# A change to a kernel

A Trainium2 kernel in Tile. Each change is traced through the code before it is run; then its result is given, and at the end why.

## The inputs

From the reference program:

~~~python
D_MODEL = 1024
BATCH = 1
SEQ = 256
DEPTH = 2
CHUNK = 64
Q_BLOCK = 128
PLE_DIM = 256
D_FF = 2816
CONV_DIM = 512
CONV_GROUPS = 8
CONV_K = 3
N_HEADS = 8
NOPE_DIM = 128
ROPE_DIM = 64
V_DIM = 128
Q_LORA = 384
KV_LORA = 256
ROPE_THETA = 10000.0
EPS = 1e-6
QK_DIM = NOPE_DIM + ROPE_DIM
ATTN_SCALE = QK_DIM ** -0.5
IN_SPLITS = (CONV_DIM, CONV_DIM, CONV_DIM, Q_LORA, KV_LORA, ROPE_DIM, D_MODEL, D_MODEL)
IN_COLS = sum(IN_SPLITS)
GLA_HEADS = 4
GLA_DK = D_MODEL // 2 // GLA_HEADS
GLA_DV = D_MODEL // GLA_HEADS
GLA_GATE_RANK = 16
GLA_TAU = 16.0
GLA_CHUNK = 64
NSA_HEADS = 16
NSA_GROUPS = 4
NSA_HPG = NSA_HEADS // NSA_GROUPS
NSA_HEAD_DIM = D_MODEL // NSA_HEADS
CMP_BLOCK = 32
CMP_STRIDE = 16
CMP_HIDDEN = 256
SLC_BLOCK = 64
SLC_TOP_N = 16
WINDOW = 512
ROPE_THETA_2 = 500000.0
ROT_DIM = NSA_HEAD_DIM // 4
N_EXPERTS = 16
N_EXPERT_GROUPS = 4
EXPERTS_PER_GROUP = N_EXPERTS // N_EXPERT_GROUPS
TOP_K = 2
D_FF_EXPERT = D_MODEL // 4
DN_ALPHA = (2 * DEPTH) ** 0.25
def setup_inputs(seed=0):
    out = dict(first_inputs(seed))
    for name, value in second_inputs(seed + 1).items():
        if name != "x":
            out[name + "_2"] = value
    return out
def setup_inputs(seed=0):
    import zlib
    import numpy as np
    out = dict(_drawn_inputs(seed))
    spreads = {}
    factors = {'nsa_cmp_pe_2': 2.721}
    for name, (base, spread) in spreads.items():
        noise = np.random.default_rng([zlib.crc32(name.encode()), seed]).standard_normal(out[name].shape)
        drawn = base * np.exp(spread * noise) if base else spread * noise
        out[name] = __import__('jax').numpy.asarray(drawn.astype(out[name].dtype))
    for name, factor in factors.items():
        out[name] = (out[name] * factor).astype(out[name].dtype)
    return out
~~~

## The kernel

This version passes the check below. Parts that the changes do not touch are left out, as marked.

~~~python
import math
from contextlib import ExitStack
import numpy as np
import concourse.bass as bass
import concourse.tile as tile
from concourse import mybir
from concourse._compat import with_exitstack
F32 = mybir.dt.float32
F32R = mybir.dt.float32r
I32 = mybir.dt.int32
AF = mybir.ActivationFunctionType
ALU = mybir.AluOpType
AX = mybir.AxisListType
P = 128
S = 256
D = 1024
DFF = 2816
NEG = -1e30
EPS = 1e-6
LN_EPS = 1e-5
ATTN_SCALE = 192 ** -0.5
# ... lines 22 to 27 stand in the diff
    cols, at = [], {}
    def put(name, a):
        a = np.asarray(a, np.float32).reshape(a.shape[0], -1)
        full = np.zeros((P, a.shape[1]), np.float32)
        full[:a.shape[0]] = a
        at[name] = (sum(c.shape[1] for c in cols), a.shape[1])
        cols.append(full)
    i = np.arange(P)
    put("ident", np.eye(P))
# ... lines 37 to 46 left out
    same = i[None, :] // 64 == i[:, None] // 64
# ... lines 48 to 52 left out
    inv2 = np.power(f32(500000.0), -np.arange(8, dtype=f32) * f32(2.0 / 16)).astype(f32)
    def tab(pos):
        ang = pos.astype(f32)[..., None] * inv2
        return np.cos(ang).astype(f32), np.sin(ang).astype(f32)
    c, s = tab(i[:, None] + P * np.arange(2)[None, :])
    put("nsa_cos", c)
    put("nsa_sin", s)
    c, s = tab(np.tile(np.arange(16) * 16 + 31, 4))
    put("cmp_cos", c)
# ... lines 62 to 67 stand in the diff
    _CONST["at"] = at
    return _CONST["arr"], _CONST["at"]
def dram(ap, offset, dims):
    return bass.AP(tensor=ap.tensor, offset=ap.offset + offset, ap=[list(d) for d in dims])
class Piece:
    def __init__(self, hi, lo, kk, cols):
        self.hi, self.lo, self.kk, self.cols = hi, lo, kk, cols
class Stream:
# ... lines 76 to 80 left out
    def add(self, key, kk, cols, parts, split=True):
        assert kk * cols <= WP, (key, kk, cols)
        self.specs.append((key, kk, cols, parts, split))
    def _load(self):
        key, kk, cols, parts, split = self.specs[self.ld]
        raw = self.raw_pool.tile([P, WP], F32, name="raw", tag="raw")
        for c0, width, src in parts:
            dst = raw[:, :kk * cols].rearrange("p (k c) -> p k c", k=kk)[:, :, c0:c0 + width]
# ... lines 89 to 91 left out
    def _split(self):
        key, kk, cols, parts, split = self.specs[self.sp]
        raw = self.raws.pop(self.sp)
        n = kk * cols
        if split:
            hi = self.hi_pool.tile([P, WP], F32R, name="hi", tag="hi")
            self.nc.scalar.activation(hi[:, :n], raw[:, :n], AF.Copy)
            lo = self.lo_pool.tile([P, WP], F32R, name="lo", tag="lo")
# ... lines 100 to 117 left out
class Rows:
# ... lines 119 to 123 left out
    def hi(self, k):
        p, j = self.idx[k]
        return p.hi[:, j, :]
    def lo(self, k):
        p, j = self.idx[k]
        return p.lo[:, j, :]
@with_exitstack
def kernel_body(ctx: ExitStack, tc: tile.TileContext, a, out, at, dbg=None):
# ... lines 132 to 139 left out
    nat = pool("nat", 2)
    gains = pool("gains", 2)
    work = pool("work", 2)
    def phase(name):
        return tc.tile_pool(name=name, bufs=2, reuse_waits="tile")
    sm = pool("sm", 6)
    psum = pool("psum", 2, space=bass.MemoryType.PSUM)
    def ps(tag, shape=(P, 512)):
        return psum.tile(list(shape), F32, name="ps_" + tag, tag=tag, bufs={"acc": 4, "mm": 2, "tp": 2}[tag])
    def b8(shape, dt=F32, name="b8"):
        return big.tile(shape, dt, name=name, tag="b8")
    def small(n, dt=F32, p=P):
        return sm.tile([p, n], dt, name=f"sm{n}", tag=f"sm{n}")
    st = Stream(nc, raw_pool, hi_pool, lo_pool, 11, 7)
    ncols = a["consts"].shape[1]
    const = cpool.tile([P, ncols], F32, name="const")
    def C(name):
        o, n = at[name]
        return const[:, o:o + n]
    ident = C("ident")
    mhalf = cpool.tile([P, 8], F32, name="mhalf")
    nc.vector.memset(mhalf, -0.5)
    ones = cpool.tile([1, P], F32, name="ones")
    nc.vector.memset(ones, 1.0)
# ... lines 164 to 166 left out
    def plan_cols(key, w, rows, c0, cols, kk=2):
        ld = w.shape[-1]
        nk = rows // P
        k = 0
        while k < nk:
# ... lines 172 to 185 stand in the diff
                                        [[2 * DFF, P], [P * 2 * DFF, 2], [1, 256]])) for j in range(2)]
        def dn(c, k):
            return [(0, D, dram(w_down, (c * 256 + k * P) * D, [[D, P], [P * D, 1], [1, D]]))]
        return gu, dn
    def moe_weights(wg, wu, wd):
        def gu(e, k):
            return [(256 * j, 256, dram(w, e * D * 256 + k * P * 256, [[256, P], [P * 256, 2], [1, 256]]))
                    for j, w in enumerate((wg, wu))]
        def dn(e, k):
            return [(0, D, dram(wd, e * 256 * D + k * P * D, [[D, P], [P * D, 1], [1, D]]))]
        return gu, dn
# ... lines 197 to 220 left out
    for n in range(2):
        plan_cols(f"gv{n}", w, D, 1024 + n * 512, 512)
    plan_cols("gr0", w, D, 2048, 528, 1)
    plan_cols("gq", w, D, 0, 512)
    plan_cols("gk", w, D, 512, 512)
    plan_cols("gr1", w, D, 2576, 512)
    for n in range(2):
# ... lines 228 to 234 stand in the diff
    plan_cols("nkw", w, D, 2048, 560, 1)
    plan_cols("nkc", w, D, 1024, 512)
    for n in range(2):
        plan_cols(f"nq{n}", w, D, n * 512, 512)
    for x in "kv":
        w1, w2 = a[f"nsa_w_cmp_{x}1_2"][0], a[f"nsa_w_cmp_{x}2_2"][0]
        for j in range(4):
            st.add("c1" + x, 4, 256, [(0, 256, dram(w1, j * 4 * P * 256, [[256, P], [P * 256, 4], [1, 256]]))], False)
        st.add("c2" + x, 2, 64, [(0, 64, dram(w2, 0, [[64, P], [P * 64, 2], [1, 64]]))], False)
# ... lines 244 to 246 left out
    def rows(key, n):
        return Rows([st.take(key) for _ in range(n)])
    def mm3(o, lh, ll, rh, rl, first, last):
        nc.tensor.matmul(o, lhsT=lh, rhs=rh, start=first, stop=False)
        nc.tensor.matmul(o, lhsT=lh, rhs=rl, start=False, stop=False)
        nc.tensor.matmul(o, lhsT=ll, rhs=rh, start=False, stop=last)
    def tok(x, k, t):
        return x[:, k, t * P:(t + 1) * P]
    def unit(o, xT, w, t, c0=0, cols=512):
# ... lines 256 to 259 left out
    def unit_T(o, xT, w, c0, ap=None):
        n = len(w)
        for k in range(n):
# ... lines 263 to 265 left out
            xh, xl = xT[0][:, k, :], xT[1][:, k, :]
# ... lines 267 to 269 left out
    def split_out(hi, lo, src):
        nc.scalar.activation(hi, src, AF.Copy)
        nc.vector.tensor_sub(lo, src, hi.bitcast(F32))
    def new_T(nk=8):
        return b8([P, nk, S], F32R, "xTh"), b8([P, nk, S], F32R, "xTl")
    def to_T(x, xT, t, k0, nk):
        for k in range(0, nk, 4):
            n = min(4, nk - k)
            p = ps("tp")
            for j in range(n):
                nc.tensor.transpose(p[:, j * P:(j + 1) * P], x[:, (k + j) * P:(k + j + 1) * P], ident)
            src = p[:, :n * P].rearrange("p (k c) -> p k c", k=n)
            split_out(xT[0][:, k0 + k:k0 + k + n, t * P:(t + 1) * P],
                      xT[1][:, k0 + k:k0 + k + n, t * P:(t + 1) * P], src)
    def bcast(src, n, tag="gain"):
# ... lines 285 to 295 left out
        nc.scalar.activation(y, x, AF.Square, accum_out=ss)
# ... lines 297 to 299 left out
        y = nat.tile([P, D], F32, name="hn", tag="hn")
        rms(h[:, t, :], gain, D, y)
        to_T(y, xT, t, 0, 8)
    def ffn(fp, key, xT, nch, finish, gate=None, after=None):
        acc = [[ps("acc") for n in range(2)] for t in range(2)]
        wgu, wdn, act, actT = {}, {}, {}, {}
        def gu(c, t):
            if t == 0:
                wgu[c] = rows(key + "gu", 4)
            p = ps("mm")
            unit(p, xT, wgu[c], t)
            sg = fp.tile([P, 256], F32, name="sg", tag="sg", bufs=3)
            nc.scalar.activation(sg, p[:, :256], AF.Silu)
            x = fp.tile([P, 256], F32, name="act", tag="act", bufs=3)
            if gate is None:
                nc.vector.tensor_mul(x, sg, p[:, 256:])
            else:
                nc.vector.scalar_tensor_tensor(x, p[:, 256:], gate(c, t), sg, op0=ALU.mult, op1=ALU.mult)
            act[c, t] = x
        def tr(c, t):
            if t == 0:
                actT[c] = (fp.tile([P, 2, S], F32R, name="aTh", tag="aTh"),
                           fp.tile([P, 2, S], F32R, name="aTl", tag="aTl"))
            to_T(act.pop((c, t)), actT[c], t, 0, 2)
        def down(c, t):
            if c not in wdn:
                wdn[c] = rows(key + "dn", 2)
            for n in range(2):
                for k in range(2):
                    mm3(acc[t][n], tok(actT[c][0], k, t), tok(actT[c][1], k, t),
                        wdn[c].hi(k)[:, n * 512:(n + 1) * 512], wdn[c].lo(k)[:, n * 512:(n + 1) * 512],
                        c == 0 and k == 0, c == nch - 1 and k == 1)
        units = [(c, t) for c in range(nch) for t in range(2)]
        for i, u in enumerate(units):
            gu(*u)
            if i >= 1:
                tr(*units[i - 1])
            if i == len(units) - 1:
                break
            if i >= 2:
                down(*units[i - 2])
        down(*units[-3]) if nch > 1 else None
        down(*units[-2])
        finish(0, acc[0])
        tr(*units[-1])
# ... lines 345 to 350 stand in the diff
    for t in range(2):
        nc.scalar.dma_start(h[:, t, :], dram(a["x"], t * P * D, [[D, P], [1, D]]))
    gain0 = bcast(a["ffn1_norm"][0], D)
    nc.scalar.dma_start(const, a["consts"])
    pos_i = res.tile([P, 2], I32, name="pos_i")
    nc.gpsimd.dma_start(pos_i, dram(a["positions"], 0, [[1, P], [P, 2]]))
    st.pump()
    xT = new_T()
# ... lines 359 to 372 left out
        for shift, dst in ((0.0, rope_s), (0.25, rope_c)):
# ... lines 374 to 389 left out
    p = ps("tp")
    nc.tensor.transpose(p[:, :24], cw_n, ident[:24, :24])
    nc.vector.tensor_copy(convw, p[:, :24])
    def rope(wp, dst, x, cos, sin, G, half):
# ... lines 394 to 401 left out
        nc.vector.tensor_add(dst[:, :, 1, :], A[:np_, :, 1, :], B[:np_, :, 0, :])
    def half_update(t, acc):
        for n in range(2):
            hh = h[:, t, n * 512:(n + 1) * 512]
            nc.vector.scalar_tensor_tensor(hh, acc[n], 0.5, hh, op0=ALU.mult, op1=ALU.add)
    def then_norm(gain, xT):
        def finish(t, acc):
            half_update(t, acc)
            norm_T(gain, t, xT)
# ... lines 411 to 416 stand in the diff
            qcT = (ma.tile([P, 3, S], F32R, name="qcTh", tag="qcTh", bufs=1),
                   ma.tile([P, 3, S], F32R, name="qcTl", tag="qcTl", bufs=1))
            kvT = (ma.tile([P, 2, S], F32R, name="kvTh", tag="kvTh", bufs=1),
                   ma.tile([P, 2, S], F32R, name="kvTl", tag="kvTl", bufs=1))
            krT = mp.tile([P, S], F32, name="krT", tag="krT", bufs=1)
            for t in range(2):
                p1, p2 = ps("acc"), ps("acc")
                unit(p1[:, :384], uT, w, t, 0, 384)
                unit(p2[:, :320], uT, w, t, 384, 320)
                y = nat.tile([P, D], F32, name="hn", tag="hn")
                rms(p1[:, :384], qg, 384, y[:, :384])
                to_T(y[:, :384], qcT, t, 0, 3)
                rms(p2[:, :256], kg, 256, y[:, 384:640])
                to_T(y[:, 384:640], kvT, t, 0, 2)
                kr = y[:, 640:768].rearrange("p (g c) -> p g c", g=2)
                nc.scalar.activation(kr, p2[:, None, 256:320].to_broadcast([P, 2, 64]), AF.Copy)
                kr4 = kr.rearrange("p g (x c) -> p g x c", x=2)
                rope(ma, kr4, kr4, rope_c[:, t, :], rope_s[:, t, :], 2, 32)
# ... lines 435 to 440 stand in the diff
            for m in range(0, 4, 2):
                p = ps("acc")
                for j in range(2):
                    unit_T(p[:, j * S:(j + 1) * S], uT, w, (m + j) * P)
                nc.scalar.activation(cT[:, m:m + 2, :], p.rearrange("p (m s) -> p m s", m=2), AF.Copy)
            w = rows(f"mB{i}2", 4)
            for m in range(0, 4, 2):
                p = ps("acc")
# ... lines 449 to 452 left out
            for m in range(4):
                cw = lambda j: convw[:, i * 12 + j * 4 + m:i * 12 + j * 4 + m + 1]
                nc.vector.tensor_scalar(y[:, m, :], z[:, m, :], cw(2), None, op0=ALU.mult)
                for j in (1, 0):
                    d = 2 - j
                    nc.vector.scalar_tensor_tensor(y[:, m, d:], z[:, m, :S - d], cw(j), y[:, m, d:],
                                                   op0=ALU.mult, op1=ALU.add)
            byT2 = b8([P, 2, 4, S], F32R, "byT")
            byT = (byT2[:, 0], byT2[:, 1])
            w = rows(f"mB{i}0", 4)
            for m in range(0, 4, 2):
                p = ps("acc")
                for j in range(2):
# ... lines 466 to 471 stand in the diff
                w = rows(f"uq{i}{hf}", 3)
                for t in range(2):
                    p = ps("mm")
                    for k in range(3):
                        sel = lambda x: x.rearrange("p (g c) -> p g c", g=4)[:, :, 128:192]
                        mm3(p[:, :256], tok(qcT[0], k, t), tok(qcT[1], k, t), sel(w.hi(k)), sel(w.lo(k)),
# ... lines 478 to 481 left out
                    pt = ps("tp")
# ... lines 483 to 487 left out
                    p = ps("mm")
# ... lines 489 to 494 left out
            for hf in range(2):
                w = rows(f"ukv{i}{hf}", 2)
                for m in range(0, 4, 2):
                    p = ps("mm")
# ... lines 499 to 501 left out
                for t in range(2):
                    p = ps("mm")
                    for k in range(2):
                        sel = lambda x: x.rearrange("p (g c) -> p g c", g=4)[:, :, 128:256]
# ... lines 506 to 511 stand in the diff
            wg = {}
            def gate_unit(j):
                n, t = divmod(j, 2)
                if t == 0:
                    wg[n] = rows(f"mG{i}{n}", 4)
                p = ps("acc")
                unit(p, uT, wg[n], t)
                sl = sig[n // 2][:, t, (n % 2) * 512:(n % 2 + 1) * 512]
                nc.scalar.activation(sl, p, AF.Tanh, scale=0.5)
                nc.vector.tensor_scalar(sl, sl, 0.5, 0.5, op0=ALU.mult, op1=ALU.add)
            probs = {}
            def scores(hd):
                b = 64 * (hd % 2)
                p = ps("mm")
                nm, sums = small(2), small(2)
                x = mb.tile([P, 384], F32, name="probs", tag="probs")
                for t in range(2):
                    ke = P * (t + 1)
                    sl = slice(0, P) if t == 0 else slice(P, 384)
# ... lines 531 to 536 left out
                for t in range(2):
                    sl = slice(0, P) if t == 0 else slice(P, 384)
                    nc.scalar.activation(x[:, sl], x[:, sl], AF.Exp, bias=nm[:, t:t + 1],
                                         accum_out=sums[:, t:t + 1])
                r = small(2)
                nc.vector.reciprocal(r, sums)
                for t in range(2):
                    sl = slice(0, P) if t == 0 else slice(P, 384)
                    nc.vector.tensor_scalar(x[:, sl], x[:, sl], r[:, t:t + 1], None, op0=ALU.mult)
                probs[hd] = x
            def mix(hd):
                x = probs.pop(hd)
                pt = ps("tp")
# ... lines 550 to 552 left out
                nc.scalar.activation(xT, pt[:, :384], AF.Copy)
                po = ps("acc")
                nc.tensor.matmul(po[:, :S], lhsT=v[:, 0, hd * P:(hd + 1) * P], rhs=xT[:, :256], start=True, stop=False)
                nc.tensor.matmul(po[:, P:S], lhsT=v[:, 1, hd * P:(hd + 1) * P], rhs=xT[:, 256:], start=False, stop=True)
                split_out(oT[0][:, hd, :], oT[1][:, hd, :], po[:, :S])
            scores(0)
            for hd in range(8):
                if hd < 7:
# ... lines 561 to 566 stand in the diff
                p = ps("acc")
                unit(p, byT, w, t)
                sl = sig[0][:, t, n * 512:(n + 1) * 512]
                nc.vector.tensor_mul(sl, sl, p)
        mT = new_T()
        for n in range(2):
            w = rows(f"mo{i}{n}", 4)
            for t in range(2):
                p = ps("acc")
# ... lines 576 to 579 left out
                nc.vector.tensor_add(s1, s1, s0)
                to_T(s1, mT, t, n * 4, 4)
        xT = new_T()
# ... lines 583 to 588 stand in the diff
                p = ps("acc")
                unit(p, xT, w, t)
                hh = h[:, t, n * 512:(n + 1) * 512]
                nc.vector.tensor_add(hh, hh, p)
# ... lines 593 to 598 stand in the diff
            for t in range(2):
                p = ps("acc")
                unit(p, pT, w, t)
                proj[n, t] = p
        for n in range(2):
            w = rows(f"pg{i}{n}", 4)
            for t in range(2):
                p = ps("mm")
# ... lines 607 to 610 left out
                hh = h[:, t, n * 512:(n + 1) * 512]
# ... lines 612 to 628 left out
                pn = nat.tile([P, D], F32, name="hn", tag="hn")[:, :256]
# ... lines 630 to 645 left out
                    y = nat.tile([P, D], F32, name="hn", tag="hn")
# ... lines 647 to 652 left out
    def layer_norm(t, acc, g, b, xT):
        y = nat.tile([P, D], F32, name="hn", tag="hn")
        stats = work.tile([P, 2, 6], F32, name="bst", tag="bst")
        for n in range(2):
            sl = slice(n * 512, (n + 1) * 512)
            nc.vector.scalar_tensor_tensor(y[:, sl], h[:, t, sl], ALPHA, acc[n], op0=ALU.mult, op1=ALU.add)
            nc.vector.bn_stats(stats[:, n, :], y[:, sl])
        ag = small(2)
        nc.vector.bn_aggr(ag, stats)
        v = small(1)
        nc.vector.tensor_scalar(v, ag[:, 1:2], LN_EPS, None, op0=ALU.add)
        r = small(1)
        nc.gpsimd.tensor_tensor(r, v, mhalf[:, :1], op=ALU.pow)
        for n in range(2):
            sl = slice(n * 512, (n + 1) * 512)
            nc.vector.scalar_tensor_tensor(y[:, sl], y[:, sl], ag[:, 0:1], g[:, sl], op0=ALU.subtract, op1=ALU.mult)
            nc.vector.scalar_tensor_tensor(h[:, t, sl], y[:, sl], r, b[:, sl], op0=ALU.mult, op1=ALU.add)
            if xT is not None:
                to_T(h[:, t, sl], xT, t, n * 4, 4)
# ... lines 672 to 677 stand in the diff
            acc = []
            for n in range(2):
                p = ps("acc")
# ... lines 681 to 691 stand in the diff
            s, bi = small(16), small(16)
# ... lines 693 to 703 stand in the diff
            top2 = small(1)
            nc.vector.tensor_reduce(top2, oh, axis=AX.X, op=ALU.max)
            nc.vector.tensor_scalar(oh, oh, top2, None, op0=ALU.is_equal)
            m, cand, sel = small(16), small(16), small(16)
            oh3 = oh[:, :, None].to_broadcast([P, 4, 4])
            m3 = m.rearrange("p (g e) -> p g e", g=4)
            pen = small(4)
            nc.vector.tensor_scalar(pen, oh, 1e30, -1e30, op0=ALU.mult, op1=ALU.add)
            nc.vector.tensor_mul(m3, b3, oh3)
            nc.vector.tensor_add(m3, m3, pen[:, :, None].to_broadcast([P, 4, 4]))
            for rnd in range(2):
                top, first = small(1), small(1)
                nc.vector.tensor_reduce(top, m, axis=AX.X, op=ALU.max)
                nc.vector.scalar_tensor_tensor(cand, m, top, C("first16"), op0=ALU.is_equal, op1=ALU.mult)
                nc.vector.tensor_reduce(first, cand, axis=AX.X, op=ALU.max)
                if rnd == 0:
                    nc.vector.tensor_scalar(sel, cand, first, None, op0=ALU.is_equal)
                    nc.vector.scalar_tensor_tensor(m, sel, -2e30, m, op0=ALU.mult, op1=ALU.add)
                else:
                    nc.vector.scalar_tensor_tensor(sel, cand, first, sel, op0=ALU.is_equal, op1=ALU.add)
            gt, tot, rt = small(16), small(1), small(1)
# ... lines 725 to 741 stand in the diff
        bup = gp.tile([1, 512], F32, name="bup", tag="bup", bufs=1)
        nc.gpsimd.dma_start(bup, dram(a["gla_b_gate_2"], 0, [[512, 1], [1, 512]]))
        ng = bcast(a["gla_norm_g_2"], 256)
        v = b8([P, 2, D], F32, "v")
        rs = b8([P, 2, D], F32, "rs")
        wv = [rows(f"gv{n}", 4) for n in range(2)]
        for t in range(2):
            for n in range(2):
                p = ps("acc")
                unit(p, xT, wv[n], t)
                nc.scalar.activation(v[:, t, n * 512:(n + 1) * 512], p, AF.Copy)
        def r_part(p, t, n):
            sl = rs[:, t, n * 512:(n + 1) * 512]
# ... lines 755 to 760 stand in the diff
        glT = gp.tile([16, S], F32, name="glT", tag="glT", bufs=1)
        nc.vector.tensor_copy(glT, p[:16, :S])
        la = b8([P, 2, 512], F32, "la")
        for t in range(2):
            p = ps("mm")
            nc.tensor.matmul(p, lhsT=glT[:, t * P:(t + 1) * P], rhs=wup, start=True, stop=False)
            nc.tensor.matmul(p, lhsT=ones, rhs=bup, start=False, stop=True)
            e = nat.tile([P, D], F32, name="hn", tag="hn")
            nc.scalar.activation(e[:, :512], p, AF.Abs)
            nc.scalar.activation(e[:, :512], e[:, :512], AF.Exp, scale=-1.0)
            nc.scalar.activation(e[:, :512], e[:, :512], AF.Ln, bias=1.0)
            nc.vector.scalar_tensor_tensor(la[:, t, :], p, 0.0, e[:, :512], op0=ALU.min, op1=ALU.subtract)
        for t in range(2):
# ... lines 774 to 779 stand in the diff
            for m in range(0, 4, 2):
                p = ps("acc")
                for x in range(2):
                    unit_T(p[:, x * S:(x + 1) * S], xT, w, (m + x) * P)
                nc.scalar.activation(qk[:, j, m:m + 2, :], p.rearrange("p (m s) -> p m s", m=2), AF.Copy,
                                     scale=128 ** -0.5 if j == 0 else 1.0)
        eb = b8([P, 2, 4, S], F32, "eb")
        kd = b8([P, 2, 4, S], F32, "kd")
        decay = gp.tile([P, 4, 4], F32, name="decay", tag="decay", bufs=1)
        kdn = gp.tile([P, 2, 4, P], F32, name="kdn", tag="kdn", bufs=1)
        for t in range(2):
            p = ps("mm")
# ... lines 792 to 799 left out
            last = gp.tile([P, 4, 2], F32, name="blast", tag="blast")
            nc.vector.tensor_copy(last, p4[:, :, :, 63])
            nc.scalar.activation(decay[:, :, 2 * t:2 * t + 2], last, AF.Exp)
            d4 = kd[:, 0, :, ts].rearrange("p h (c s) -> p h c s", c=2)
            nc.vector.tensor_sub(d4, last[:, :, :, None].to_broadcast([P, 4, 2, 64]), p4)
# ... lines 805 to 808 left out
            pt = ps("tp")
            for hd in range(4):
# ... lines 811 to 816 stand in the diff
        for t in range(2):
            p = ps("mm")
            ts = slice(t * P, (t + 1) * P)
# ... lines 820 to 824 left out
        for n in range(3):
# ... lines 826 to 828 left out
            for hp in range(2):
                p = ps("acc")
# ... lines 831 to 834 left out
                if n == 0:
                    nc.scalar.activation(cur[:, 2 * hp:2 * hp + 2, :], p.rearrange("p (h d) -> p h d", h=2), AF.Copy)
                else:
                    for x in range(2):
                        hd = 2 * hp + x
                        nc.vector.scalar_tensor_tensor(cur[:, hd, :], states[n][:, hd, :], decay[:, hd, n:n + 1],
                                                       p[:, x * 256:(x + 1) * 256], op0=ALU.mult, op1=ALU.add)
            states[n + 1] = cur
        w = rows("gr1", 4)
        for t in range(2):
# ... lines 845 to 850 stand in the diff
            y = nat.tile([P, D], F32, name="hn", tag="hn")
            for hp in range(2):
                p = ps("acc")
# ... lines 854 to 868 left out
            for hd in range(4):
                sl = slice(hd * 256, (hd + 1) * 256)
# ... lines 871 to 874 left out
    def nsa(np_, xT, yT):
# ... lines 876 to 879 left out
        pt = ps("tp")
# ... lines 881 to 885 left out
        for br, (key, npc) in enumerate((("nks", 4), ("nkw", 8))):
            w = rows(key, npc)
            for t in range(2):
                p = ps("acc")
# ... lines 890 to 896 left out
                pt = ps("tp")
                for g in range(4):
                    nc.tensor.transpose(pt[:, g * P:(g + 1) * P], kd[:, g].rearrange("p u d -> p (u d)"), ident)
                nc.scalar.activation(kT[:, br, :, t * P:(t + 1) * P], pt.rearrange("p (g c) -> p g c", g=4), AF.Copy)
                if br == 1:
                    p = ps("mm")
# ... lines 903 to 908 stand in the diff
            X[x] = b8([P, 16, 4, 16], F32, "X" + x)
            nc.vector.memset(X[x][:, :, :, 15:16], 0.0)
            x2[x] = nat.tile([P, D], F32, name="hn", tag="hn").rearrange("p (g s) -> p g s", g=4)
        for t in range(2):
            p = ps("acc")
            unit(p, xT, w, t)
            for j, x in enumerate("kv"):
                kd = np_.tile([P, 4, 2, 64], F32, name="kd", tag="kd")
                nc.scalar.activation(kd, p[:, j * 256:(j + 1) * 256].rearrange("p (g d) -> p g d", g=4)[:, :, None, :]
                                     .to_broadcast([P, 4, 2, 64]), AF.Copy)
                pt = ps("tp")
                for g in range(4):
                    nc.tensor.transpose(pt[:, g * P:(g + 1) * P], kd[:, g].rearrange("p u d -> p (u d)"), ident)
                p3 = pt.rearrange("p (g s) -> p g s", g=4)
                nc.scalar.activation(x2[x][:64, :, t * P:(t + 1) * P], p3[:64], AF.Copy)
                nc.vector.tensor_copy(x2[x][64:, :, max(t * P - 1, 0):(t + 1) * P - 1], p3[64:, :, 1 - t:])
        for x in "kv":
# ... lines 926 to 931 stand in the diff
            w = rows(f"nq{n}", 4)
            for t in range(2):
                p = ps("acc")
                unit(p, xT, w, t)
                q = qn_[:, t, n * 512:(n + 1) * 512]
                nc.scalar.activation(q, p, AF.Copy, scale=0.125)
                q8 = q.rearrange("p (h d) -> p h d", h=8)[:, :, 0:16].rearrange("p g (x c) -> p g x c", x=2)
                rope(np_, q8, q8, cos[:, t, :], sin[:, t, :], 8, 8)
                pt = ps("tp")
# ... lines 941 to 946 stand in the diff
        h1T = hv[:, 1, :512].rearrange("p (c g u b) -> p c g u b", c=2, g=4, u=4)
        for x in "kv":
            w1 = Rows([st.take("c1" + x) for _ in range(4)])
            p = ps("acc")
            for c in range(16):
                nc.tensor.matmul(p[:64, :256], lhsT=X[x][:, c].rearrange("p g b -> p (g b)"), rhs=w1.hi(c),
# ... lines 953 to 955 left out
            pt = ps("tp")
            for c in range(2):
                nc.tensor.transpose(pt[:, c * 64:(c + 1) * 64], h1[:, c * P:(c + 1) * P], ident[:64, :64])
            for c in range(2):
                src = pt[:, c * 64:(c + 1) * 64]
# ... lines 961 to 966 left out
            p = ps("acc")
            if x == "k":
# ... lines 969 to 974 left out
                pt = ps("tp")
                nc.tensor.transpose(pt[:, :64], kc.rearrange("p u d -> p (u d)"), ident[:64, :64])
                nc.vector.tensor_copy(kcT, pt[:, :64].rearrange("p (g b) -> p g b", g=4))
            else:
                for g in range(4):
                    for c in range(2):
                        nc.tensor.matmul(p[:64, g * 64:(g + 1) * 64],
                                         lhsT=h1T[:, c, g].rearrange("p u b -> p (u b)"),
                                         rhs=w2.hi(c), start=c == 0, stop=c == 1)
# ... lines 984 to 989 stand in the diff
            p3 = [ps("mm")[:, :P].rearrange("p (h b) -> p h b", h=8) for _ in range(2)]
            for hd in range(16):
# ... lines 992 to 994 left out
            x = np_.tile([P, 16, 16], F32, name="pc", tag="pc", bufs=1)
            mk = C("cmp_mask").rearrange("p (t b) -> p t b", t=2)[:, t, None, :].to_broadcast([P, 8, 16])
# ... lines 997 to 1000 left out
            nc.vector.tensor_sub(x, x, mx[:, :, None].to_broadcast([P, 16, 16]))
            nc.scalar.activation(x, x, AF.Exp)
            nc.vector.tensor_reduce(sums, x, axis=AX.X, op=ALU.add)
            nc.vector.reciprocal(wt, sums)
            nc.vector.scalar_tensor_tensor(wt, wt, C("cmp_any")[:, t:t + 1], g4[:, t, :, 0], op0=ALU.mult, op1=ALU.mult)
            nc.vector.tensor_mul(x, x, wt[:, :, None].to_broadcast([P, 16, 16]))
            pt = ps("tp")
            for g in range(4):
# ... lines 1009 to 1014 stand in the diff
        def scores(hd):
            b, g = 64 * (hd % 2), hd // 4
# ... lines 1017 to 1019 left out
            for t in range(2):
                ke = P * (t + 1)
                p = ps("mm")
# ... lines 1023 to 1030 left out
                for br in range(2):
                    nc.scalar.activation(x[:, br, :], x[:, br, :], AF.Exp, bias=nm[:, t, br:br + 1],
                                         accum_out=sums[:, t, br:br + 1])
# ... lines 1034 to 1042 left out
        def mix(hd):
            g, b = hd // 4, 64 * (hd % 2)
            if hd % 2 == 0:
                po[0] = ps("acc")
# ... lines 1047 to 1050 left out
            pt1, pt2 = ps("tp"), ps("tp")
# ... lines 1052 to 1064 left out
            if hd % 2 == 1:
                split_out(oT[0][:, hd // 2, :], oT[1][:, hd // 2, :], po[0][:, :S])
# ... lines 1067 to 1070 left out
            mix(hd)
        proj_ln("no", oT, 1, yT)
    yT = new_T()
# ... lines 1074 to 1087 stand in the diff
        'gla_norm_g_2', 'gla_w_out_2', 'nsa_w_in_2', 'nsa_w_cmp_k1_2', 'nsa_w_cmp_k2_2', 'nsa_w_cmp_v1_2',
        'nsa_w_cmp_v2_2', 'nsa_cmp_pe_2', 'nsa_w_out_2', 'moe_w_router_2', 'moe_b_router_2', 'moe_w_gate_2',
        'moe_w_up_2', 'moe_w_down_2', 'ln_g_2', 'ln_b_2']
# ... lines 1091 to 1094 left out
    consts, at = _constants()
# ... lines 1096 to 1106 left out
~~~

## The check

Each version is built for the chip and then run in the instruction-level simulator with its race detector on. The run must end, and the outputs must be finite and agree with the reference within bounds. A version can fail by a data race, a semaphore race, a deadlock, NaN or inf, wrong values, a read of memory that it has not written, or a refusal by the build. The simulator fills memory that was never written with NaN and refuses most reads of bytes that still belong to an earlier tile. Tile gives a tile its slot at its first write; tiles of one tag take their slots in the order in which the code first writes them, while other ready work may be reordered; a deadlock over slots is found when the kernel is built.

## Change 1, to the kernel above

~~~diff
--- before.py
+++ after.py
@@ -22,6 +22,7 @@
 ALPHA = 4 ** 0.25
 WP = 1024
 _CONST = {}
+MARK = lambda n: None
 def _constants():
     if _CONST:
         return _CONST["arr"], _CONST["at"]
@@ -62,6 +63,9 @@
     put("cmp_sin", s)
     r = np.arange(64)
     put("blockdiag", (r[:, None] // 16 == np.arange(4)[None, :]).astype(np.float32))
+    put("iota", np.broadcast_to(i.astype(np.float32), (P, P)))
+    put("before", (i[:, None] < i[None, :]).astype(np.float32))
+    put("ones", np.ones((P, P)))
     put("first4", np.broadcast_to(4.0 - np.arange(4), (P, 4)))
     put("first16", np.broadcast_to(16.0 - np.arange(16), (P, 16)))
     _CONST["arr"] = np.ascontiguousarray(np.concatenate(cols, 1))
@@ -172,14 +176,14 @@
             n = min(kk, nk - k)
             st.add(key, n, cols, [(0, cols, dram(w, k * P * ld + c0, [[ld, P], [P * ld, n], [1, cols]]))])
             k += n
-    def plan_ffn(key, gu, down, nch):
-        for c in range(nch + 1):
+    def plan_ffn(key, gu, down, nch, lag=1):
+        for c in range(nch + lag):
             if c < nch:
                 for k in range(0, 8, 2):
                     st.add(key + "gu", 2, 512, gu(c, k))
-            if c:
+            if c >= lag:
                 for k in range(2):
-                    st.add(key + "dn", 1, D, down(c - 1, k))
+                    st.add(key + "dn", 1, D, down(c - lag, k))
     def ffn_weights(w_gu, w_down):
         def gu(c, k):
             return [(256 * j, 256, dram(w_gu, k * P * 2 * DFF + j * DFF + c * 256,
@@ -228,7 +232,7 @@
         plan_cols(f"go{n}", a["gla_w_out_2"][0], D, n * 512, 512)
     def plan_moe(i):
         plan_cols(f"rt{i}", a["moe_w_router_2"], D, 0, 16, 8)
-        plan_ffn(f"me{i}", *moe_weights(a["moe_w_gate_2"][i], a["moe_w_up_2"][i], a["moe_w_down_2"][i]), 16)
+        plan_ffn(f"me{i}", *moe_weights(a["moe_w_gate_2"][i], a["moe_w_up_2"][i], a["moe_w_down_2"][i]), 16, 2)
     plan_moe(0)
     w = a["nsa_w_in_2"][0]
     plan_cols("nks", w, D, 1536, 512)
@@ -345,6 +349,7 @@
         down(*units[-1])
         finish(1, acc[1])
     def dump(name):
+        MARK("after " + name)
         if dbg is not None and name in dbg:
             for t in range(2):
                 nc.gpsimd.dma_start(dbg[name][t * P:(t + 1) * P, :], h[:, t, :])
@@ -411,6 +416,7 @@
         return finish
     def mixer(mp, i, uT, gain_next):
         with phase("mixa") as ma:
+            MARK("mA")
             qg = bcast(a["q_norm"][i], 384)
             kg = bcast(a["kv_norm"][i], 256)
             w = rows(f"mA{i}", 8)
@@ -435,6 +441,7 @@
                 pt = ps("tp")
                 nc.tensor.transpose(pt[:, :P], y[:, 640:768], ident)
                 nc.vector.tensor_copy(krT[:, t * P:(t + 1) * P], pt[:, :P])
+            MARK("mConv")
             cT = nat.tile([P, D], F32, name="hn", tag="hn").rearrange("p (m s) -> p m s", m=4)
             z = nat.tile([P, D], F32, name="hn", tag="hn").rearrange("p (m s) -> p m s", m=4)
             w = rows(f"mB{i}1", 4)
@@ -466,6 +473,7 @@
                     unit_T(p[:, j * S:(j + 1) * S], uT, w, (m + j) * P)
                 nc.vector.tensor_mul(y[:, m:m + 2, :], y[:, m:m + 2, :], p.rearrange("p (m s) -> p m s", m=2))
                 split_out(byT[0][:, m:m + 2, :], byT[1][:, m:m + 2, :], y[:, m:m + 2, :])
+            MARK("mUp")
             qn = b8([P, 8, S], F32, "qn")
             qrT = mp.tile([P, 4, S], F32, name="qrT", tag="qrT", bufs=1)
             for hf in range(2):
@@ -506,6 +514,7 @@
                         mm3(p, tok(kvT[0], k, t), tok(kvT[1], k, t), sel(w.hi(k)), sel(w.lo(k)), k == 0, k == 1)
                     nc.scalar.activation(v[:, t, hf * 512:(hf + 1) * 512], p, AF.Copy)
         with phase("mixb") as mb:
+            MARK("mAttn")
             sig = [b8([P, 2, D], F32, "sig") for _ in range(2)]
             oT = new_T()
             mask = C("mla_mask")
@@ -561,6 +570,7 @@
                     scores(hd + 1)
                 gate_unit(hd)
                 mix(hd)
+        MARK("mOut")
         for n in range(2):
             w = rows(f"co{i}{n}", 2)
             for t in range(2):
@@ -583,6 +593,7 @@
         out_proj(f"wo{i}", mT, lambda t: norm_T(gain_next, t, xT))
         return xT
     def out_proj(key, xT, then):
+        MARK("out_proj")
         for n in range(2):
             w = rows(f"{key}{n}", 4)
             for t in range(2):
@@ -593,6 +604,7 @@
                 if n == 1:
                     then(t)
     def ple(pp, i, xT, pT, then):
+        MARK("ple")
         proj = {}
         for n in range(2):
             w = rows(f"pp{i}{n}", 1)
@@ -672,6 +684,7 @@
     def ln_params(i, j):
         return bcast(a["ln_g_2"][i, j], D), bcast(a["ln_b_2"][i, j], D)
     def proj_ln(key, xT, i, yT):
+        MARK("proj_ln")
         g, b = ln_params(i, 0)
         ws = [rows(f"{key}{n}", 4) for n in range(2)]
         for t in range(2):
@@ -681,11 +694,11 @@
                 unit(p, xT, ws[n], t)
                 acc.append(p)
             layer_norm(t, acc, g, b, yT)
-    def moe(i, xT, yT):
+    def moe(fp, i, xT, last):
         rb = bcast(a["moe_b_router_2"], 16, "rb")
-        g, b = ln_params(i, 1)
+        g_ln, b_ln = ln_params(i, 1)
         w = rows(f"rt{i}", 1)
-        gates = {}
+        gates, hot = {}, {}
         def router(t):
             p = ps("mm")
             unit(p[:, :16], xT, w, t, 0, 16)
@@ -693,11 +706,13 @@
             nc.scalar.activation(s, p[:, :16], AF.Sigmoid)
             nc.vector.tensor_add(bi, s, rb)
             b3 = bi.rearrange("p (g e) -> p g e", g=4)
-            pr = work.tile([P, 4, 6], F32, name="pairs", tag="pairs")
+            pr = fp.tile([P, 4, 6], F32, name="pairs", tag="pairs")
             nc.vector.tensor_add(pr[:, :, 0:3], b3[:, :, 0:3], b3[:, :, 1:4])
             nc.vector.tensor_add(pr[:, :, 3:5], b3[:, :, 0:2], b3[:, :, 2:4])
             nc.vector.tensor_add(pr[:, :, 5:6], b3[:, :, 0:1], b3[:, :, 3:4])
-            gs, top, oh = small(4), small(1), small(4)
+            gs, top = small(4), small(1)
+            hg = fp.tile([P, 4], F32, name="hg", tag="hg", bufs=2)
+            oh = hg
             nc.vector.tensor_reduce(gs, pr, axis=AX.X, op=ALU.max)
             nc.vector.tensor_reduce(top, gs, axis=AX.X, op=ALU.max)
             nc.vector.scalar_tensor_tensor(oh, gs, top, C("first4"), op0=ALU.is_equal, op1=ALU.mult)
@@ -725,17 +740,179 @@
             nc.vector.tensor_mul(gt, s, sel)
             nc.vector.tensor_reduce(tot, gt, axis=AX.X, op=ALU.add)
             nc.vector.reciprocal(rt, tot)
-            gg = work.tile([P, 16], F32, name="gates", tag="gates", bufs=2)
+            gg = fp.tile([P, 16], F32, name="gates", tag="gates", bufs=2)
             nc.vector.tensor_scalar(gg, gt, rt, None, op0=ALU.mult)
-            gates[t] = gg
-        for t in range(2):
+            gates[t], hot[t] = gg, hg
+        xh, xl = b8([P, 2, D], F32R, "xh"), b8([P, 2, D], F32R, "xl")
+        OHs = b8([P, 2, 2 * 512], F32R, "OH")
+        OH = OHs[:, 0].rearrange("p (t g s) -> p t g s", t=2, g=4)
+        OHT = OHs[:, 1].rearrange("p (g s) -> p g s", g=4)
+        pos = fp.tile([P, 2], F32, name="pos", tag="pos", bufs=1)
+        for t in range(2):
+            split_out(xh[:, t], xl[:, t], h[:, t, :])
             router(t)
-        def finish(t, acc):
-            layer_norm(t, acc, g, b, yT)
-            if yT is None:
+            p = ps("mm")
+            nc.tensor.matmul(p[:, :4], lhsT=C("before"), rhs=hot[t], start=True, stop=t == 0)
+            if t:
+                nc.tensor.matmul(p[:, :4], lhsT=C("ones"), rhs=hot[0], start=False, stop=True)
+            junk = small(4)
+            nc.vector.scalar_tensor_tensor(junk, p[:, :4], 1.0, hot[t], op0=ALU.mult, op1=ALU.mult,
+                                           accum_out=pos[:, t:t + 1])
+            eq = fp.tile([P, P], F32, name="eq", tag="eq", bufs=1)
+            nc.vector.tensor_scalar(eq, C("iota"), pos[:, t:t + 1], None, op0=ALU.is_equal)
+            nc.vector.tensor_mul(OH[:, t], eq[:, None, :].to_broadcast([P, 4, P]),
+                                 hot[t][:, :, None].to_broadcast([P, 4, P]))
+        p = ps("mm")
+        for t in range(2):
+            nc.tensor.matmul(p[:, :4], lhsT=C("ones"), rhs=hot[t], start=t == 0, stop=t == 1)
+        over, top = fp.tile([P, 4], F32, name="over", tag="over", bufs=1), small(1)
+        nc.vector.tensor_reduce(top, p[:, :4], axis=AX.X, op=ALU.max)
+        nc.vector.tensor_scalar(over, p[:, :4], float(P), None, op0=ALU.is_gt)
+        count = fp.tile([1, 1], I32, name="count", tag="count", bufs=1)
+        nc.vector.tensor_copy(count, top[:1, :])
+        xg = [[b8([P, 4, 512], F32R, "xg") for _ in range(2)] for _ in range(2)]
+        for c in range(8):
+            for j, src in enumerate((xh, xl)):
+                p = ps("acc")
+                for t in range(2):
+                    nc.tensor.matmul(p, lhsT=src[:, t, c * P:(c + 1) * P], rhs=OH[:, t].rearrange("p g s -> p (g s)"),
+                                     start=t == 0, stop=t == 1)
+                dst = xg[c // 4][j][:, c % 4, :]
+                if j == 0:
+                    nc.scalar.activation(dst, p, AF.Copy)
+                else:
+                    nc.vector.tensor_copy(dst, p)
+        p = ps("mm")
+        for g in range(4):
+            for t in range(2):
+                nc.tensor.matmul(p[:, 4 * g:4 * g + 4], lhsT=OH[:, t, g, :].bitcast(F32),
+                                 rhs=gates[t][:, 4 * g:4 * g + 4], start=t == 0, stop=t == 1)
+        gslot = fp.tile([P, 16], F32, name="gslot", tag="gslot", bufs=1)
+        nc.vector.tensor_copy(gslot, p[:, :16])
+        for t in range(2):
+            pt = ps("tp")
+            for g in range(4):
+                nc.tensor.transpose(pt[:, g * P:(g + 1) * P], OH[:, t, g, :].bitcast(F32), ident)
+            nc.scalar.activation(OHT[:, :, t * P:(t + 1) * P], pt.rearrange("p (g s) -> p g s", g=4), AF.Copy)
+        wgu, wdn, act, actT, acc, ys = {}, {}, {}, {}, {}, {}
+        def gu(e):
+            wgu[e] = rows(f"me{i}gu", 4)
+            g = e // 4
+            p = ps("mm")
+            for k in range(8):
+                sl = lambda j: xg[k // 4][j][:, k % 4, g * P:(g + 1) * P]
+                mm3(p, sl(0), sl(1), wgu[e].hi(k), wgu[e].lo(k), k == 0, k == 7)
+            sg = fp.tile([P, 256], F32, name="sg", tag="sg", bufs=3)
+            nc.scalar.activation(sg, p[:, :256], AF.Silu)
+            x = fp.tile([P, 256], F32, name="act", tag="act", bufs=3)
+            nc.vector.scalar_tensor_tensor(x, p[:, 256:], gslot[:, e:e + 1], sg, op0=ALU.mult, op1=ALU.mult)
+            act[e] = x
+        def tr(e):
+            aT = (fp.tile([P, 2, P], F32R, name="aTh", tag="aTh"), fp.tile([P, 2, P], F32R, name="aTl", tag="aTl"))
+            to_T(act.pop(e), aT, 0, 0, 2)
+            actT[e] = aT
+        def down(e):
+            wd = rows(f"me{i}dn", 2)
+            g = e // 4
+            if e % 4 == 0:
+                acc[g] = [ps("acc") for _ in range(2)]
+            aT = actT.pop(e)
+            for n in range(2):
+                for k in range(2):
+                    mm3(acc[g][n], aT[0][:, k, :], aT[1][:, k, :], wd.hi(k)[:, n * 512:(n + 1) * 512],
+                        wd.lo(k)[:, n * 512:(n + 1) * 512], e % 4 == 0 and k == 0, e % 4 == 3 and k == 1)
+            if e % 4 == 3:
+                ys[g] = b8([P, 2, D], F32R, "ys")
+                for n in range(2):
+                    sl = slice(n * 512, (n + 1) * 512)
+                    split_out(ys[g][:, 0, sl], ys[g][:, 1, sl], acc[g][n])
+        def overflow():
+            oh = fp.tile([P, 2, P], F32, name="ohv", tag="ohv", bufs=1)
+            for t in range(2):
+                ov, ps_ = small(1), small(1)
+                junk = small(4)
+                nc.vector.scalar_tensor_tensor(junk, over, 1.0, hot[t], op0=ALU.mult, op1=ALU.mult, accum_out=ov)
+                nc.vector.tensor_scalar(ps_, pos[:, t:t + 1], -float(P), None, op0=ALU.add)
+                nc.vector.tensor_scalar(oh[:, t], C("iota"), ps_, ov, op0=ALU.is_equal, op1=ALU.mult)
+            xv = nat.tile([P, D], F32, name="hn", tag="hn")
+            for c in range(8):
+                p = ps("tp")
+                for t in range(2):
+                    nc.tensor.matmul(p[:, :P], lhsT=h[:, t, c * P:(c + 1) * P], rhs=oh[:, t], start=t == 0, stop=t == 1)
+                nc.vector.tensor_copy(xv[:, c * P:(c + 1) * P], p[:, :P])
+            p = ps("tp")
+            for t in range(2):
+                nc.tensor.matmul(p[:, :16], lhsT=oh[:, t], rhs=gates[t], start=t == 0, stop=t == 1)
+            gv = fp.tile([P, 16], F32, name="gv", tag="gv", bufs=1)
+            nc.vector.tensor_copy(gv, p[:, :16])
+            accv = [ps("acc") for _ in range(2)]
+            gu_w, dn_w = moe_weights(a["moe_w_gate_2"][i], a["moe_w_up_2"][i], a["moe_w_down_2"][i])
+            for e in range(16):
+                p = ps("mm")
+                for k in range(0, 8, 2):
+                    wv = fp.tile([P, 2, 512], F32, name="wv", tag="wv", bufs=1)
+                    for c0, width, src in gu_w(e, k):
+                        nc.gpsimd.dma_start(wv[:, :, c0:c0 + width], src)
+                    for j in range(2):
+                        nc.tensor.matmul(p, lhsT=xv[:, (k + j) * P:(k + j + 1) * P], rhs=wv[:, j, :],
+                                         start=k + j == 0, stop=k + j == 7)
+                sg = fp.tile([P, 256], F32, name="sgv", tag="sgv", bufs=1)
+                nc.scalar.activation(sg, p[:, :256], AF.Silu)
+                x = fp.tile([P, 256], F32, name="actv", tag="actv", bufs=1)
+                nc.vector.scalar_tensor_tensor(x, p[:, 256:], gv[:, e:e + 1], sg, op0=ALU.mult, op1=ALU.mult)
+                pt = ps("tp")
+                for k in range(2):
+                    nc.tensor.transpose(pt[:, k * P:(k + 1) * P], x[:, k * P:(k + 1) * P], ident)
+                xt = fp.tile([P, 256], F32, name="xtv", tag="xtv", bufs=1)
+                nc.vector.tensor_copy(xt, pt[:, :256])
+                for k in range(2):
+                    wv = fp.tile([P, 2, 512], F32, name="wv", tag="wv", bufs=1)
+                    for c0, width, src in dn_w(e, k):
+                        nc.gpsimd.dma_start(wv.rearrange("p n c -> p (n c)")[:, None, :], src)
+                    for n in range(2):
+                        nc.tensor.matmul(accv[n], lhsT=xt[:, k * P:(k + 1) * P], rhs=wv[:, n, :],
+                                         start=e == 0 and k == 0, stop=e == 15 and k == 1)
+            yv = nat.tile([P, D], F32, name="hn", tag="hn")
+            for n in range(2):
+                nc.vector.tensor_copy(yv[:, n * 512:(n + 1) * 512], accv[n])
+            for t in range(2):
+                pt = ps("tp")
+                nc.tensor.transpose(pt[:, :P], oh[:, t], ident)
+                ot = fp.tile([P, 256], F32, name="xtv", tag="xtv", bufs=1)
+                nc.vector.tensor_copy(ot[:, :P], pt[:, :P])
+                for n in range(2):
+                    p = ps("mm")
+                    nc.tensor.matmul(p, lhsT=ot[:, :P], rhs=yv[:, n * 512:(n + 1) * 512], start=True, stop=True)
+                    hh = h[:, t, n * 512:(n + 1) * 512]
+                    nc.vector.scalar_tensor_tensor(hh, p, 1.0 / ALPHA, hh, op0=ALU.mult, op1=ALU.add)
+        E = mybir.EngineType
+        n_top = nc.values_load(count[0:1, 0:1], engines=(E.Pool, E.Activation, E.PE, E.DVE))
+        with tc.If(n_top > P):
+            overflow()
+        for e in range(16):
+            gu(e)
+            if e >= 1:
+                tr(e - 1)
+            if e >= 2:
+                down(e - 2)
+        tr(15)
+        down(14)
+        down(15)
+        yT = None if last else new_T()
+        for t in range(2):
+            out_acc = []
+            for n in range(2):
+                p = ps("acc")
+                for g in range(4):
+                    for j in range(2):
+                        nc.tensor.matmul(p, lhsT=OHT[:, g, t * P:(t + 1) * P],
+                                         rhs=ys[g][:, j, n * 512:(n + 1) * 512],
+                                         start=g == 0 and j == 0, stop=g == 3 and j == 1)
+                out_acc.append(p)
+            layer_norm(t, out_acc, g_ln, b_ln, yT)
+            if last:
                 nc.sync.dma_start(dram(out, t * P * D, [[D, P], [1, D]]), h[:, t, :])
-        with phase("moe") as fp:
-            ffn(fp, f"me{i}", xT, 16, finish, gate=lambda e, t: gates[t][:, e:e + 1])
+        return yT
     def gla(gp, xT, yT):
         wup = gp.tile([16, 512], F32, name="wup", tag="wup", bufs=1)
         nc.gpsimd.dma_start(wup, dram(a["gla_w_gate_up_2"], 0, [[512, 16], [1, 512]]))
@@ -755,6 +932,7 @@
             nc.scalar.activation(sl, p, AF.Silu)
             s3 = sl.rearrange("p (h d) -> p h d", h=2)
             nc.vector.tensor_mul(s3, s3, ng[:, None, :].to_broadcast([P, 2, 256]))
+        MARK("gla_gate")
         w = rows("gr0", 8)
         p = ps("mm")
         unit_T(p[:, :S], xT, w, 0)
@@ -774,6 +952,7 @@
             p = ps("acc")
             unit(p, xT, w, t, 16, 512)
             r_part(p, t, 0)
+        MARK("gla_qk")
         qk = b8([P, 2, 4, S], F32, "qkT")
         for j, key in enumerate(("gq", "gk")):
             w = rows(key, 4)
@@ -811,6 +990,7 @@
                 nc.tensor.transpose(pt[:, hd * P:(hd + 1) * P], kd[:, 0, hd, ts], ident)
             nc.vector.tensor_copy(kdn[:, t], pt.rearrange("p (h s) -> p h s", h=4))
         qd, kneg = eb[:, 0], kd[:, 1]
+        MARK("gla_attn")
         sT = b8([P, 2, 4, P], F32, "sT")
         nc.vector.memset(sT, 0.0)
         tri = C("gla_tri").bitcast(I32)[:, None, :].to_broadcast([P, 4, P])
@@ -845,6 +1025,7 @@
             p = ps("acc")
             unit(p, xT, w, t, 0, 512)
             r_part(p, t, 1)
+        MARK("gla_o")
         oT = new_T()
         for t in range(2):
             po, ss = [], small(4)
@@ -903,6 +1084,7 @@
                     unit(p[:, :48], xT, w, t, 512, 48)
                     nc.scalar.activation(gt[:, t, :], p[:, :48], AF.Tanh, scale=0.5)
                     nc.vector.tensor_scalar(gt[:, t, :], gt[:, t, :], 0.5, 0.5, op0=ALU.mult, op1=ALU.add)
+        MARK("nsa_kc")
         w = rows("nkc", 4)
         X, x2 = {}, {}
         for x in "kv":
@@ -926,6 +1108,7 @@
             for c in range(16):
                 nc.vector.tensor_scalar(X[x][:, c, :, :15], x2[x][:, :, 2 * c:2 * c + 225:16], pe[:, c:c + 1], None,
                                         op0=ALU.add)
+        MARK("nsa_q")
         qn_ = b8([P, 2, D], F32, "q")
         qT = b8([P, 8, S], F32, "qT")
         for n in range(2):
@@ -941,6 +1124,7 @@
                 for j in range(4):
                     nc.tensor.transpose(pt[:, j * P:(j + 1) * P], q[:, j * P:(j + 1) * P], ident)
                 nc.vector.tensor_copy(qT[:, n * 4:n * 4 + 4, t * P:(t + 1) * P], pt.rearrange("p (g c) -> p g c", g=4))
+        MARK("nsa_cmp")
         kcT = np_.tile([P, 4, 16], F32, name="kcT", tag="kcT", bufs=1)
         hv = b8([P, 2, 1024], F32, "hv")
         vblk = hv[:64, 0].rearrange("p (g h d) -> p g h d", g=4, h=4)
@@ -984,6 +1168,7 @@
                 nc.vector.tensor_mul(
                     vblk, p[:64, :256].rearrange("p (g d) -> p g d", g=4)[:, :, None, :].to_broadcast([64, 4, 4, 64]),
                     C("blockdiag")[:64, None, :, None].to_broadcast([64, 4, 4, 64]))
+        MARK("nsa_cb")
         g4 = gt.rearrange("p t (h b) -> p t h b", b=3)
         pcT = b8([64, 4, S], F32, "pcT")
         for t in range(2):
@@ -1009,6 +1194,7 @@
                 nc.tensor.transpose(pt[:64, g * P:(g + 1) * P], x[:, 4 * g:4 * g + 4, :].rearrange("p h b -> p (h b)"),
                                     ident)
             nc.vector.tensor_copy(pcT[:, :, t * P:(t + 1) * P], pt[:64].rearrange("p (g c) -> p g c", g=4))
+        MARK("nsa_attn")
         oT = new_T()
         mask = C("nsa_mask")
         probs = {}
@@ -1074,14 +1260,15 @@
     with phase("gla") as gp:
         gla(gp, xT, yT)
     dump("gla")
-    xT = new_T()
-    moe(0, yT, xT)
+    with phase("moe0") as fp:
+        xT = moe(fp, 0, yT, False)
     dump("moe0")
     yT = new_T()
     with phase("nsa") as np_:
         nsa(np_, xT, yT)
     dump("nsa")
-    moe(1, yT, None)
+    with phase("moe1") as fp:
+        moe(fp, 1, yT, True)
 _INS = ['x', 'p', 'positions', 'ffn1_norm', 'ffn1_w_gu', 'ffn1_w_down', 'mix_norm', 'w_in', 'conv_w', 'w_conv_out',
         'q_norm', 'kv_norm', 'w_uq', 'w_ukv', 'w_mla_out', 'w_o', 'ffn2_norm', 'ffn2_w_gu', 'ffn2_w_down',
         'ple_norm', 'w_ple_gate', 'w_ple_proj', 'final_norm', 'gla_w_in_2', 'gla_w_gate_up_2', 'gla_b_gate_2',
~~~

### Trace

1. Hunks in order.
- `MARK = lambda n: None` and every `MARK(...)` call: no instruction is emitted.
- Constants `iota`, `before`, `ones`: 128 columns each, so `const` grows by 3*128*4 = 1536 B per partition.
- `plan_ffn` gains `lag`; `plan_moe` passes 2. This alters the order of weight pieces.
- `moe` takes a phase pool `fp`; `pairs`, `hg` and `gates` move into it.
- New routing: b8 tiles `xh`, `xl`, `OHs`, four `xg`, four `ys`, and `yT`. PSUM tags acc (4), mm (2) and tp (2) are used.
- `overflow()` sits under `tc.If(n_top > P)`, with a register loaded from `count`.
- The final calls open phases `moe0` and `moe1`; `moe` now makes its own output tile pair.

2. Is the weight order right? With lag 2 the plan gives c=0: gu0; c=1: gu1; c=2: gu2, dn0; c=15: gu15, dn13; c=16: dn14; c=17: dn15. Consumption: e=0 `gu(0)`; e=1 `gu(1)`, `tr(0)`; e=2 `gu(2)`, `tr(1)`, `down(0)`; e=15 `gu(15)`, `tr(14)`, `down(13)`; then `tr(15)`, `down(14)`, `down(15)`. Each gu takes 4 pieces and each down 2, so the orders match. For the plain FFN, `c >= 1` equals the old `if c`.

3. Are the slot positions right? `before[p,j] = p < j`, so `lhsT=C("before")` gives row j the count of earlier tokens per group. For t=1 the first matmul has stop False, and `C("ones")` against `hot[0]` adds the first half's totals. Multiplying by `hot[t]` with `accum_out` leaves the token's own rank, an exact small integer. `eq` compares it to iota 0..127, so ranks 128 and above get an all-zero row of `OH`. `hg` is the router's `oh` after its last `is_equal`, with two slots for t=0 and 1.

4. Shapes of the gather. `OHs[:, 0]` has 1024 elements = 2*4*128; `OHT` = 4*256 = 1024. For c=0, `lhsT=src[:, t, 0:128]` is token by dim and the rhs is token by 512, so PSUM gets dim by (g, slot), one bank. `dst` is `xg[0][j][:, 0, :]`; c=5 goes to `xg[1][j][:, 1, :]`; c=7 fills the last row. Both operands are F32R. The gate gather uses `.bitcast(F32)` against F32 `gates`, and the routing counts use F32 on both sides, so no pair mixes types.

5. Does `first_mm` harm the gate gather? Four groups share one mm bank, columns 4g..4g+3. Group g runs t=0 then t=1 to its end before g+1 starts. The Trainium skill's PSUM page says a starting matmul clears the whole bank's bits but not its data, and here no finished group adds again. The counts group in `p[:, :4]` has its own tile. The long groups of `acc[g][n]` each own a bank, so a start in another bank leaves them alone.

6. Could b8 run short? At 8 KiB each, the gather's peak is input pair 2 + `xh`, `xl` 2 + `OHs` 1 + `xg` 4 = 9. The attention of the passing version keeps `uT` 2, `byT2` 1, `qn` 1, `kn` 1, `v` 1, the first `sig` 1 and `oT` 2 = 9 live on printed lines alone, so nine slots exist. The input pair's last read is the router, and `xh`/`xl` die after the gather. `ys[0]` is written at e=5, `ys[1]` at e=9, `ys[2]` at e=13: 1+4+3 = 8 at most before `gu(15)`. After it come `ys[3]`, and `yT` once `xg` is free. No later first write is needed to release an earlier tile.

7. PSUM slots: `down(0)` takes two acc banks, held through `down(3)`, which ends in `split_out`. `acc[1]` at `down(4)` has the other two. Final `out_acc` takes two per t, read by `layer_norm`. In `overflow`, `accv` takes two acc banks while mm and tp rotate; the gather's acc tiles already have their readers ahead of the If. No cycle appears.

8. Overflow arithmetic. With 256 tokens at most one group exceeds 128, so `over` marks at most one. `ps_ = pos - 128` is 0..127 only for missed tokens. `lhsT=h` chunk, `rhs=oh[:, t]` gives `xv` as dim by slot, right as `lhsT` for the experts. `wv` is [P,2,512], filled by two 256-column DMAs, or as 1024 contiguous elements for the down rows. Gates of unchosen experts are zero in `gv`, so all 16 may run. The result adds `1/ALPHA` times y to `h`, and `layer_norm` multiplies `h` by ALPHA: consistent.

9. Does the `h` update disturb the main path? `xh` and `xl` are split from `h` before the If, and Tile tracks the write-after-read. Inside, `xv` reads all of `h` before the `hh` writes, which depend on it through `yv`. If the branch is skipped, `h` holds its old, initialised value.

10. Is the branch legal across engines? The body uses gpsimd DMA, PE, ACT and DVE; `values_load` names Pool, Activation, PE and DVE. No `st.take` or sync DMA lies inside. `count` is written by `tensor_copy(count, top[:1, :])` before the load, a DVE cast of an exact integer. How the block treats the engine without the register is not printed; the engine list covers every engine with work inside.

11. Slots inside the branch: `xv` and `yv` fit the two `hn` slots; `wv`, `sgv`, `actv` and `xtv` have one slot each and are read before the next first write. `ot` reuses `xtv` after the last expert's matmuls.

12. Experts and scatter. `gu(0)` uses `xg[k//4][j][:, k%4, 0:128]`, `gu(7)` group 1, `gu(15)` group 3, columns 384..511. `actT` is [P,2,P], and `to_T` with t=0 writes columns 0..127. `ys[g]` hi and lo each fill 1024 columns before the scatter reads them. `OHT` is slot by token, correct as `lhsT`. Empty slots carry zero gates.

13. Space: `fp` holds sg 3 + act 3 + aT 4 + wv 4 + ohv, sgv, actv, xtv 4 + eq 0.5 KiB plus small tiles, about 19 KiB, against 14 KiB for the old phase. The sizes of the other pools are left out, so no total can be formed; the mixer's printed tiles alone take 15 KiB without its rope temporaries.

14. Weighing: every read has a writer, slots close, and the values agree algebraically. The riskiest new access is the conditional update of `h`; `n_top` with its four engines and the tracked dependencies of `hh` close it. Remaining doubts are space and the builder's handling of the If. The forecast is a pass.

Verdict before the run: it passes the check (chance of passing: 77 in 100).

### Result

The version passed the check.

## Why change 1 passed

A near version deadlocked:

~~~text
DeadlockException: Deadlock detected!
Tile gain_15926 (needed by I-15927, InstDMACopy from kernel.py::290) is waiting for a slot of tag 'gain1024' of pool 'gains' (bufs=2); all of that tag's slots are held by gain_11894, gain_11896.
Tile act_12635 (needed by I-12558, BassTileConditionalBlock from kernel.py::897) is waiting for a slot of tag 'act' (without tag= or offset=, a tile's tag is its name) of pool 'moe0' (bufs=3); only 1 of that tag's slots is held (by act_12518), but this control-flow block can't start until as many are free as its body uses.
[cut]
~~~

From that version to this one:

~~~diff
--- before.py
+++ after.py
@@ -857,12 +857,12 @@
                         nc.tensor.matmul(p, lhsT=xv[:, (k + j) * P:(k + j + 1) * P], rhs=wv[:, j, :],
                                          start=k + j == 0, stop=k + j == 7)
-                sg = fp.tile([P, 256], F32, name="sg", tag="sg", bufs=3)
+                sg = fp.tile([P, 256], F32, name="sgv", tag="sgv", bufs=1)
                 nc.scalar.activation(sg, p[:, :256], AF.Silu)
-                x = fp.tile([P, 256], F32, name="act", tag="act", bufs=3)
+                x = fp.tile([P, 256], F32, name="actv", tag="actv", bufs=1)
                 nc.vector.scalar_tensor_tensor(x, p[:, 256:], gv[:, e:e + 1], sg, op0=ALU.mult, op1=ALU.mult)
                 pt = ps("tp")
                 for k in range(2):
                     nc.tensor.transpose(pt[:, k * P:(k + 1) * P], x[:, k * P:(k + 1) * P], ident)
-                xt = fp.tile([P, 256], F32, name="sg", tag="sg", bufs=3)
+                xt = fp.tile([P, 256], F32, name="xtv", tag="xtv", bufs=1)
                 nc.vector.tensor_copy(xt, pt[:, :256])
                 for k in range(2):
@@ -879,5 +879,5 @@
                 pt = ps("tp")
                 nc.tensor.transpose(pt[:, :P], oh[:, t], ident)
-                ot = fp.tile([P, 256], F32, name="sg", tag="sg", bufs=3)
+                ot = fp.tile([P, 256], F32, name="xtv", tag="xtv", bufs=1)
                 nc.vector.tensor_copy(ot[:, :P], pt[:, :P])
                 for n in range(2):
@@ -887,4 +887,7 @@
                     nc.vector.scalar_tensor_tensor(hh, p, 1.0 / ALPHA, hh, op0=ALU.mult, op1=ALU.add)
         E = mybir.EngineType
+        n_top = nc.values_load(count[0:1, 0:1], engines=(E.Pool, E.Activation, E.PE, E.DVE))
+        with tc.If(n_top > P):
+            overflow()
         for e in range(16):
             gu(e)
@@ -893,8 +896,4 @@
             if e >= 2:
                 down(e - 2)
-            if e == 4:
-                n_top = nc.values_load(count[0:1, 0:1], engines=(E.Pool, E.Activation, E.PE, E.DVE))
-                with tc.If(n_top > P):
-                    overflow()
         tr(15)
         down(14)
~~~

The easiest place to break was `with tc.If(n_top > P):`. By the message, a control-flow block "can't start until as many are free as its body uses", tag by tag.

In the near version the block came at `e == 4`, after `gu(4)`, `tr(3)` and `down(2)`. `act[4]` was then still unread, because its reader `tr(4)` comes after the block. The body took its own `x` from the same `act` tag of 3 slots. The message shows one slot held, by act_12518, likely that tile. The body likely counts as using all 3, since it writes 16 such tiles, so the block waited for a slot that only later code frees. The `gain1024` wait is likely a consequence: both slots are held, likely by `g_ln` and `b_ln`, which the final `layer_norm` still needs.

Here the block stands before `gu(0)`, so no `act` tile is live. The body also has tags of its own, `sgv`, `actv` and `xtv`, with `bufs=1`. PSUM is clear as well: the last gather tiles are read by `tensor_copy(gslot, p[:, :16])` and the `OHT` copy ahead of the block, the gather's `acc` tiles are read by the copies into `dst`, and outside the block `acc` is not taken again until `down(0)`. Either edit alone is not run.

On a chip. No chip run of this version is shown, and a pass in the simulator leaves that open.

The trace in hindsight. The forecast was right. Step 11, on the body's one-slot tags, comes nearest to what decided it, with step 7 ("already have their readers ahead of the If") on PSUM. Neither stated the block's rule that its slots be free at entry, and step 14 named the update of `h` as riskiest instead.

Step 6 is false: "on printed lines alone" counts 9, but the creations of the mixer's `kn` and `v` are left out, as is that of `uT`. Its "gather's peak" of 9 is also false: the input pair's last reader, the router, precedes the first `xg`, so 2 + 1 + 4 = 7 must be live. The later 8 is right.

The pass settles the doubts of steps 10 and 13 for the build: the four-engine register load and the space.

To carry over. When a Tile `If` block is placed in a software-pipelined loop, list for each tag of which its body first writes a tile the tiles still live at that point whose readers come after the block; as the message puts it, the block can't start until as many of that tag's slots are free as its body uses.
